# A change to a kernel

A Trainium2 kernel in raw Bass. Each change is traced through the code before it is run; then its result is given, and at the end why.

## The inputs

From the reference program:

~~~python
D_MODEL = 1024
BATCH = 1
SEQ = 512
DEPTH = 2
DEC_BATCH = 8
DEC_SEQ = 1
PAST_LEN = 512
PAGE_SIZE = 128
N_EVEN = (DEPTH + 1) // 2
N_ODD = DEPTH // 2
RMS_EPS = 1e-6
NEG = -1e30
HEAD_DIM = 64
A_HEADS = 8
A_WIDTH = A_HEADS * HEAD_DIM
A_BRANCHES = ((128, 1), (512, 4), (2048, 16))
A_MAX_WINDOW = 2048
A_KEYS = 128
A_BLOCK = 128
POOL_WINDOWS = (2, 4, 8, 16)
POOL_GROUPS = 4
POOL_WIDTH = D_MODEL - A_WIDTH
POOL_GROUP_DIM = POOL_WIDTH // POOL_GROUPS
POOL_HIST = max(POOL_WINDOWS) - 1
EVEN_IN = 3 * A_WIDTH + POOL_WIDTH
EVEN_MIX = A_WIDTH + POOL_WIDTH
GDN_HEADS = 8
GDN_DK = 128
GDN_DV = 128
GDN_QK = GDN_HEADS * GDN_DK
GDN_VW = GDN_HEADS * GDN_DV
GDN_CONV_CH = 2 * GDN_QK + GDN_VW
CONV_WIDTH = 4
GDN_CHUNK = 64
ODD_IN = GDN_CONV_CH + GDN_VW + 2 * GDN_HEADS
FFN_HIDDEN = -(-8 * D_MODEL // (3 * 256)) * 256
kernel_name = 'hybrid_dilated_pool_gdn_decoder_step'
F32 = jnp.float32
~~~

The reference program's inputs, by name, type and shape:

~~~text
x_prompt: float32 [1, 512, 1024]
x_sample: float32 [8, 1, 1024]
state_a_k: float32 [1, 8, 512, 8, 64]
state_a_v: float32 [1, 8, 512, 8, 64]
state_pool: float32 [1, 8, 15, 512]
state_conv: float32 [1, 8, 3, 3072]
state_gdn: float32 [1, 8, 8, 128, 128]
norm_mix: float32 [2, 1024]
norm_ffn: float32 [2, 1024]
w_in_a: float32 [1, 1024, 2048]
w_out_a: float32 [1, 1024, 1024]
w_pool: float32 [1, 4, 128, 128]
pool_scale: float32 [1, 512]
w_in_c: float32 [1, 1024, 4112]
w_conv_c: float32 [1, 4, 3072]
a_log_c: float32 [1, 8]
dt_bias_c: float32 [1, 8]
norm_out_c: float32 [1, 128]
w_out_c: float32 [1, 1024, 1024]
w_ffn_gate: float32 [2, 1024, 2816]
w_ffn_up: float32 [2, 1024, 2816]
w_ffn_down: float32 [2, 2816, 1024]
norm_final: float32 [1024]
~~~

## The kernel

This version passes the check below. Parts that the changes do not touch are left out, as marked.

~~~python
import math
from contextlib import ExitStack
import concourse.bass as bass
import numpy as np
from concourse import mybir
F32 = mybir.dt.float32
F32R = mybir.dt.float32r
ALU = mybir.AluOpType
ACT = mybir.ActivationFunctionType
AX = mybir.AxisListType
P = 128
D_MODEL = 1024
SEQ = 512
NS = 8
T = SEQ + NS
TH = T // 2
KD = D_MODEL // P
# ... lines 18 to 20 left out
PAST = 512
POOL_HIST = 15
POOL_WINDOWS = (2, 4, 8, 16)
QB = SEQ // P
# ... lines 25 to 30 stand in the diff
SLOT = 2048
LEVELS = (1, 2, 4, 8, 16, 32, 64)
EPS = 1e-6
NEG = -1e30
KEYS_A = 128
KEYS_B = 96
KEYS = KEYS_A + KEYS_B + 1
# ... lines 38 to 44 stand in the diff
N_FFN1 = N_OUT_C + KD
N_ALL = N_FFN1 + N_FFN
BLOCK = KD * P
# ... lines 48 to 93 left out
def attention_table():
    d = np.arange(P)[:, None] + 3 * P - np.arange(SEQ)[None, :]
    count = np.vectorize(log_count)(np.arange(-P, SEQ + P + 1))
# ... lines 97 to 109 left out
NORM_ROWS = (0, 2, 1, 3, 4)
class Steps:
    def __init__(self, sem, names):
        self.sem, self.names, self.n = sem, {x: n for n, x in enumerate(names)}, 0
        assert len(self.names) == len(names)
    def at(self, name, turn=0):
        return turn * len(self.names) + self.names[name] + 1
    def all(self, turn=1):
        return turn * len(self.names)
    def done(self, name, instruction):
        assert self.names[name] == self.n % len(self.names), (name, self.n)
        self.n += 1
        instruction.then_inc(self.sem, 1)
def build(nc, a, o):
    ctx = ExitStack()
    with ctx:
        def sem(name):
            return ctx.enter_context(nc.semaphore(name))
        def sb(name, cols, dt=F32, stack=ctx):
            shape = [P, *cols] if isinstance(cols, (list, tuple)) else [P, cols]
            return stack.enter_context(nc.sbuf_tensor(name, shape, dt))
        NL = len(LEVELS)
        xT = sb("xT", [KD, T])
        const = sb("const", C_END)
        par = sb("par", 48)
        wconv = sb("wconv", [CONV, 3 * GH])
        rstd = sb("rstd", T)
        ssum = sb("ssum", T)
        sq = sb("sq", [2, T])
        w_raw = sb("w_raw", [2, BLOCK])
        w_hi = sb("w_hi", [2, BLOCK], F32R)
        w_lo = sb("w_lo", [2, BLOCK], F32R)
        with ExitStack() as s:
            gateT = sb("gateT", [KD, T], F32, s)
        with ExitStack() as s:
# ... lines 145 to 150 stand in the diff
        h_lo = sb("h_lo", [KD, T], F32R)
        with ExitStack() as s:
            x_tok = sb("x_tok", [QB, D_MODEL], F32, s)
# ... lines 154 to 156 left out
        with ExitStack() as s:
# ... lines 158 to 173 left out
            with ExitStack() as s1:
# ... lines 175 to 177 left out
                o_tok = sb("o_tok", [QB, P], F32, s1)
                dec_sel = sb("dec_sel", P, F32, s1)
                att_col = sb("att_col", [2, 4, QB], F32, s1)
            with ExitStack() as s1:
                histT = sb("histT", [4, NS, POOL_HIST], F32, s1)
                cnt = sb("cnt", [4, T], F32, s1)
                wpool = sb("wpool", [4, P], F32, s1)
                run = sb("run", [2, T], F32, s1)
                tail = sb("tail", NS, F32, s1)
                pooled = sb("pooled", [2, T], F32, s1)
        with ExitStack() as s:
            gate_n = sb("gate_n", T, F32, s)
# ... lines 190 to 195 stand in the diff
            delta = sb("delta", G_END, F32, s)
            chist = sb("chist", [3 * GH, NS, CONV - 1], F32, s)
            cprod = sb("cprod", [3 * GH, NS], F32, s)
# ... lines 199 to 204 left out
            with ExitStack() as s1:
                rows = sb("rows", T, F32, s1)
                wab_hi = sb("wab_hi", [KD, P], F32R, s1)
# ... lines 208 to 258 left out
        acc = ctx.enter_context(nc.psum_tensor("acc", [P, 4, 512], F32))
        aux = ctx.enter_context(nc.psum_tensor("aux", [P, 4, 512], F32))
# ... lines 261 to 264 left out
        def apart(engine):
            engine.nop()
        def half_cols(x, n, second=False):
            k = x.rearrange("p c (k two s) -> p (c k) two s", two=2, s=1 << n)
            return k[:, :, 1 if second else 0, :]
        def odd_even(x):
            return x.rearrange("p (g two) m -> p two g m", two=2)
        def kept(n):
            d = 2 * P + (1 << n)
            two = tw[:, 0:2 * d].rearrange("p (two d) -> p two d", two=2)[:, :, 0:2 * P]
# ... lines 275 to 280 stand in the diff
            return aux[:, 2 * pair:2 * pair + 2, 0:TH]
        def gate_rows(h):
            if h < 4:
# ... lines 284 to 287 left out
        def column(tensor, n):
            return tensor[:, n:n + 1] if isinstance(n, int) else tensor[:, bass.ds(n, 1)]
# ... lines 290 to 303 left out
        w_loaded = [sem("w_loaded0"), sem("w_loaded1")]
        w_hi_made, w_lo_made = sem("w_hi_made"), sem("w_lo_made")
        acc_full = sem("acc_full")
# ... lines 307 to 312 stand in the diff
        k_stored = [sem("k_stored0"), sem("k_stored1")]
        delta_in, crow_in, wab_in, acol_in, s_read, s_stored, st_stored, zr_stored = (
            sem(n) for n in ("delta_in", "crow_in", "wab_in", "acol_in", "s_read", "s_stored", "st_stored", "zr_stored"))
        stored = sem("stored")
        copied = sem("copied")
        y_stored = sem("y_stored")
        y_fin_made = sem("y_fin_made")
        up = {e: Steps(sem(f"up_{e}"), n) for e, n in {
# ... lines 321 to 323 left out
        }.items()}
# ... lines 325 to 401 left out
        at = {e: Steps(sem(f"mix_{e}"), n) for e, n in
              {"pe": pe_att, "dve": dve_att, "act": act_att, "pool": pool_att}.items()}
# ... lines 404 to 434 left out
        gate_silu, gate_og, gate_hi, gate_lo = (sem(f"gate_{n}") for n in ("silu", "og", "hi", "lo"))
# ... lines 436 to 441 left out
        def column_blocks(w, k0=0, kt=KD, cols=None):
# ... lines 443 to 446 left out
        def _(sp):
            def load(n, slot, src, kt=KD):
                if not isinstance(n, int) or n >= 2:
                    sp.wait_ge(w_lo_made, n - 1)
                sp.dma_start(w_raw[:, slot, 0:kt * P].rearrange("p (k m) -> p k m", m=P), src).then_inc(w_loaded[slot], 16)
# ... lines 452 to 459 left out
            def cached(dst, src, t, signal):
                keys = src[0, :, :, 2 * t:2 * t + 2].rearrange("b t h d -> t b (h d)")
                sp.dma_start(dst[:, :, 0, :], keys[PAST - KEYS_A:PAST]).then_inc(signal, 16)
                sp.dma_start(dst[0:KEYS_B, :, 1, :], keys[0:PAST - KEYS_A:4]).then_inc(signal, 16)
# ... lines 464 to 487 left out
            cached(cv[0], a["state_a_v"], 2, cv_in[0])
            own_values(1)
            load(N_OUT_A, 0, out_a[0])
            sp.wait_ge(pe_at.sem, pe_at.at("dec_out1"))
            cached(cv[1], a["state_a_v"], 3, cv_in[1])
            own_values(2)
            load(N_OUT_A + 1, 1, out_a[1])
            own_values(3)
            sp.dma_start(o["pool_sample"][0, :, 0:POOL_HIST - 1, :], a["state_pool"][0, :, 1:POOL_HIST, :]).then_inc(copied, 16)
            sp.dma_start(o["conv_sample"][0, :, 0:CONV - 2, :], a["state_conv"][0, :, 1:CONV - 1, :]).then_inc(copied, 16)
            for n in range(2, KD, 1):
# ... lines 499 to 516 stand in the diff
                    k0 += kt
            ffn(0, N_FFN0)
            in_c = column_blocks(w_in_c, cols=4 * QK)
            out_c = column_blocks(w_out_c)
            a_dve, b_dve = ga["dve"], gb["dve"]
            def turn(it, par, b_on=True, ahead=None):
                if not isinstance(it, int) or it:
                    conv_prompt = o["conv_prompt"][0, 0].rearrange("i (r h m) -> h i r m", r=3, m=P)[it - 1]
                    conv_sample = o["conv_sample"][0, :, CONV - 2].rearrange("b (r h m) -> h b r m", r=3, m=P)[it - 1]
                if b_on:
                    gdn_prompt = o["gdn_prompt"][0, 0].rearrange("h k v -> h k v")[it - 2]
                    gdn_sample = o["gdn_sample"][0].rearrange("b h k v -> h k b v")[it - 2]
                    if not isinstance(it, int) or it > 2:
                        sp.wait_ge(s_stored, 16 * (it - 2))
                    sp.dma_start(s_in[:], a["state_gdn"][0].rearrange("b h k v -> h k b v")[it - 2]).then_inc(s_read, 16)
                load(N_IN_C + 3 * it + 2, par, in_c[2 * GH + it])
                if not isinstance(it, int) or it:
                    sp.wait_ge(a_dve.sem, a_dve.at("z_v", it - 1))
                    sp.dma_start(conv_prompt, z_rows[0:3]).then_inc(zr_stored, 16)
                    sp.dma_start(conv_sample, z_rows[3:11]).then_inc(zr_stored, 16)
                load(N_IN_C + 3 * it + 3, 1 - par, ahead[0] if ahead else in_c[it + 1])
                if b_on:
                    sp.wait_ge(b_dve.sem, b_dve.at(f"s{QB - 1}", it - 2))
                    sp.dma_start(gdn_prompt, state[:]).then_inc(st_stored, 16)
                load(N_IN_C + 3 * it + 4, par, ahead[1] if ahead else in_c[GH + it + 1])
                if b_on:
                    sp.wait_ge(b_dve.sem, b_dve.at("s_new", it - 2))
                    sp.dma_start(gdn_sample, s_in[:]).then_inc(s_stored, 16)
            def tail_turn(it, first, second, third):
                gdn_prompt = o["gdn_prompt"][0, 0][it - 2]
                gdn_sample = o["gdn_sample"][0].rearrange("b h k v -> h k b v")[it - 2]
                sp.wait_ge(s_stored, 16 * (it - 2))
# ... lines 549 to 552 left out
                sp.dma_start(o["conv_prompt"][0, 0].rearrange("i (r h m) -> h i r m", r=3, m=P)[it - 1], z_rows[0:3]).then_inc(zr_stored, 16)
                sp.dma_start(o["conv_sample"][0, :, CONV - 2].rearrange("b (r h m) -> h b r m", r=3, m=P)[it - 1], z_rows[3:11]).then_inc(zr_stored, 16)
# ... lines 555 to 557 left out
                sp.dma_start(gdn_prompt, state[:]).then_inc(st_stored, 16)
# ... lines 559 to 561 left out
                sp.dma_start(gdn_sample, s_in[:]).then_inc(s_stored, 16)
# ... lines 563 to 575 left out
            sp.wait_ge(s_stored, 16 * (GH - 1))
# ... lines 577 to 592 left out
            whole, low, high = slice(0, D_MODEL), slice(0, D_MODEL // 2), slice(D_MODEL // 2, D_MODEL)
# ... lines 594 to 602 left out
            sp.wait_ge(stored, 16 * 5)
            for q in range(2):
                sp.wait_ge(k_stored[q], 32)
            sp.wait_ge(copied, 16 * (2 * NS + 2))
            sp.wait_ge(s_stored, 16 * GH)
            sp.wait_ge(st_stored, 16 * GH)
            sp.wait_ge(zr_stored, 32 * GH)
        @block.tensor
        def _(pe):
            def product(n, slot, kt, xh, xl, hi_at=None, lo_at=None):
                if not isinstance(n, int) or n >= 2:
                    pe.wait_ge(acc_read, n - 1)
                pe.wait_ge(w_hi_made, n + 1)
                thirds = ((w_hi, xh, hi_at), (w_hi, xl, lo_at), (w_lo, xh, None))
                late = kt - 1 if hi_at else kt
                runs = [(part, range(late)) for part in range(3)] + [(part, range(late, kt)) for part in range(3)]
                for part, ks in runs:
                    w, x, ready = thirds[part]
                    if part == 2:
                        pe.wait_ge(w_lo_made, n + 1)
                    for k in ks:
                        if ready:
                            pe.wait_ge(*ready(k))
                        for b in range(2):
                            last = nc.tensor.matmul(acc[:, 2 * slot + b, 0:TH], w[:, slot, k * P:(k + 1) * P],
                                                    x[:, k, b * TH:(b + 1) * TH], start=part == 0 and k == 0,
                                                    stop=part == 2 and k == kt - 1)
                last.then_inc(acc_full, 1)
            def product_by_halves(n, slot, kt, xh, xl):
                pe.wait_ge(acc_read, n - 1)
                pe.wait_ge(w_hi_made, n + 1)
                pe.wait_ge(w_lo_made, n + 1)
                for b in range(2):
                    for part, (w, x) in enumerate(((w_hi, xh), (w_hi, xl), (w_lo, xh))):
                        for k in range(kt):
                            last = nc.tensor.matmul(acc[:, 2 * slot + b, 0:TH], w[:, slot, k * P:(k + 1) * P],
                                                    x[:, k, b * TH:(b + 1) * TH], start=part == 0 and k == 0,
                                                    stop=part == 2 and k == kt - 1)
                    if b == 0:
                        fin["pe"].done("half", last)
                last.then_inc(acc_full, 1)
            def norm_sum(k):
                pe.wait_ge(ss_added, KD * k)
                for b in range(2):
                    mm = nc.tensor.matmul(aux[:, b, 0:TH], ones, ssum[:, b * TH:(b + 1) * TH], start=True, stop=True)
# ... lines 648 to 665 stand in the diff
                        product_by_halves(N_ALL - 1, 1, kt, g_hi, g_lo)
                    base += KD
                    g_base += kt
# ... lines 669 to 681 left out
                    U.done("par", nc.tensor.transpose(aux[:, 3, 64:64 + 96], par_rows[0:96, 1], ident[0:96, 0:96]))
# ... lines 683 to 692 left out
            def first_two(part, n, tiles):
# ... lines 694 to 698 left out
                for k in tiles:
                    pe.wait_ge(ready, k + 1)
                    for b in range(2):
                        last = nc.tensor.matmul(acc[:, 2 * n + b, 0:TH], w[:, n, k * P:(k + 1) * P], x[:, k, b * TH:(b + 1) * TH],
                                                start=part == 0 and k == 0, stop=part == 2 and k == KD - 1)
                if part == 2:
                    last.then_inc(acc_full, 1)
# ... lines 706 to 724 left out
            A, dve_at, act_at = at["pe"], at["dve"], at["act"]
            def turn_v(t):
                pe.wait_ge(acc_read, N_V + t + 1)
# ... lines 728 to 785 left out
            def value_sixth(j):
# ... lines 787 to 793 left out
                for k in range(4 * (j % 2), 4 * (j % 2) + 4):
                    for b in range(2):
                        last = nc.tensor.matmul(acc[:, b, 0:TH], w[:, n % 2, k * P:(k + 1) * P], x[:, k, b * TH:(b + 1) * TH],
# ... lines 797 to 805 left out
            def out_part(part, heads, m=0):
                w, x = ((w_hi, g_hi), (w_hi, g_lo), (w_lo, g_hi))[part]
                for k in heads:
                    for b in range(2):
                        last = nc.tensor.matmul(acc[:, 2 * m + b, 0:TH], w[:, m, k * P:(k + 1) * P], x[:, k, b * TH:(b + 1) * TH],
# ... lines 811 to 936 left out
            for part in range(3):
                last = out_part(part, [3])
# ... lines 939 to 941 left out
            for part in range(3):
                last = out_part(part, [3], 1)
# ... lines 944 to 949 left out
            def product_sixth(n, slot, j):
                first = isinstance(n, int) and n == N_IN_C
# ... lines 952 to 957 left out
                for k in range(4 * (j % 2), 4 * (j % 2) + 4):
                    if first and j < 4:
                        pe.wait_ge(*normed(2)["hi_at" if j < 2 else "lo_at"](k))
                    for b in range(2):
                        last = nc.tensor.matmul(acc[:, 2 * slot + b, 0:TH], w[:, slot, k * P:(k + 1) * P],
# ... lines 963 to 1002 left out
            def out_third(m, part, heads):
# ... lines 1004 to 1013 left out
                for k in heads:
                    for b in range(2):
                        last = nc.tensor.matmul(acc[:, 2 * m + b, 0:TH], w[:, m, k * P:(k + 1) * P], x[:, k, b * TH:(b + 1) * TH],
# ... lines 1017 to 1040 left out
            def turn(it, par, g_on, a_on, b_on, c_on):
# ... lines 1042 to 1074 left out
                def pairs(name, bank, at, n, op):
                    for g in range(QB // 2):
                        last = op(aux[:, bank, at + g * n:at + (g + 1) * n], g)
# ... lines 1078 to 1302 left out
            for m in range(2):
# ... lines 1304 to 1306 left out
                for part in (0, 2, 1):
                    last = out_third(m, part, [GH - 1])
# ... lines 1309 to 1325 left out
            pe.wait_ge(rstd_made, 4)
# ... lines 1327 to 1332 left out
            Z.done("sums", nc.tensor.matmul(acc[:, 2, 2 * QB:2 * QB + 2], s_tok[:, 0], ones[:, 0:2], start=True, stop=True))
# ... lines 1334 to 1337 left out
            pe.wait_ge(acc_read, N_ALL)
# ... lines 1339 to 1343 left out
        def _(act):
            def convert(n, slot, turn, kt=KD):
                act.wait_ge(w_loaded[slot], 16 * turn + 16)
                if not isinstance(n, int) or n >= 2:
                    act.wait_ge(acc_full, n - 1)
                nc.scalar.activation(w_hi[:, slot, 0:kt * P], w_raw[:, slot, 0:kt * P], ACT.Copy).then_inc(w_hi_made, 1)
            def gamma(k, m):
                return column(par, KD * NORM_ROWS[k] + m)
            def norm_tile(k, m, slot, x_sem, x_at):
# ... lines 1353 to 1359 left out
                if k < 4:
                    nc.scalar.activation(h_hi[:, m], xT[:, m], ACT.Copy, scale=gamma(k, m)).then_inc(h_hi_made, 1)
                if k and not final:
                    nc.scalar.activation(sq[:, slot], xT[:, m], ACT.Square).then_inc(sq_made, 1)
                if k == 4:
                    nc.scalar.activation(y_fin[:, m], xT[:, m], ACT.Copy, scale=gamma(k, m)).then_inc(y_fin_made, 1)
            def norm_factor(k):
                nc.scalar.preload_act_table_set("natural_log_exp_and_others")
                act.wait_ge(ss_full, k + 1)
                nc.scalar.activation(halves(rstd), auxv(0), ACT.Ln, bias=eps_col, scale=1.0 / D_MODEL).then_inc(ln_made, 1)
                act.wait_ge(ln_made, k + 1)
                nc.scalar.activation(rstd[:], rstd[:], ACT.Exp, scale=-0.5).then_inc(rstd_made, 1)
            def ffn(k, base, g_base):
# ... lines 1373 to 1394 stand in the diff
                            for s in range(2):
                                convert(base + 2 * i + s + 1, 1 - s, base // 2 + i + s)
                    else:
                        convert(base + 1, 1, base // 2, kt)
                        with act.Fori(0, KD // 2 - 1) as i:
                            for s in range(2):
                                convert(base + 2 * i + s + 2, s, base // 2 + i + 1, kt)
                                norm_tile(k + 1, 2 * i + s, s, acc_read, base + 2 * i + s + 1)
                        if base + KD < N_ALL:
                            convert(base + KD, 0, (base + KD) // 2)
                        for s in range(2):
                            norm_tile(k + 1, KD - 2 + s, s, acc_read, base + KD - 1 + s)
                    base += KD
# ... lines 1408 to 1435 left out
            nc.scalar.activation(rstd[:, SEQ:T], aux[:, 1, 0:NS], ACT.Ln, bias=eps_col, scale=1.0 / D_MODEL).then_inc(ln_made, 1)
            act.wait_ge(ln_made, 1)
            nc.scalar.activation(rstd[:], rstd[:], ACT.Exp, scale=-0.5).then_inc(rstd_made, 1)
            A, pe_at, dve_at = at["act"], at["pe"], at["dve"]
            def keep_k(x):
                act.wait_ge(pe_at.sem, pe_at.at(f"k_turned{x}"))
                if x >= 2:
                    act.wait_ge(k_stored[x % 2], 16)
# ... lines 1444 to 1507 left out
            act.wait_ge(pre_dve.sem, pre_dve.at("sp"))
# ... lines 1509 to 1536 left out
            def turn(it, par, base, g_on, a_on, b_on, c_on):
# ... lines 1538 to 1564 left out
                def silu(stage, name, h, out):
# ... lines 1566 to 1731 left out
            act.wait_ge(Z.sem, Z.at("rstd"))
# ... lines 1733 to 1737 left out
        def _(dve):
            def convert(n, slot, kt=KD):
                dve.wait_ge(w_hi_made, n + 1)
                nc.vector.tensor_tensor(w_lo[:, slot, 0:kt * P], w_raw[:, slot, 0:kt * P], w_hi[:, slot, 0:kt * P].bitcast(F32),
                                        ALU.subtract).then_inc(w_lo_made, 1)
            def norm_tile(k, m, x_sem=None, x_at=None):
# ... lines 1744 to 1746 left out
                nc.vector.scalar_tensor_tensor(h_lo[:, m], xT[:, m], column(par, KD * NORM_ROWS[k] + m), h_hi[:, m].bitcast(F32),
                                               ALU.mult, ALU.subtract).then_inc(h_lo_made, 1)
            def add_to_stream(n, m, slot):
# ... lines 1750 to 1752 left out
                dve.wait_ge(acc_full, n + 1)
                nc.vector.tensor_tensor(halves(xT[:, m]), accv(slot), halves(xT[:, m]), ALU.add).then_inc(acc_read, 1)
            def add_last(m, slot):
                Z, half = fin["dve"], (slice(0, TH), slice(TH, T))
# ... lines 1757 to 1763 left out
                dve.wait_ge(fin["pe"].sem, fin["pe"].at("half"))
                Z.done("add_a", nc.vector.tensor_tensor(xT[:, m, half[0]], acc[:, 2 * slot, 0:TH], xT[:, m, half[0]], ALU.add))
                squares(0, [(Z.sem, Z.at("add_a")), (ss_added, KD * 4 - 2)])
                dve.wait_ge(acc_full, N_ALL)
                nc.vector.tensor_tensor(xT[:, m, half[1]], acc[:, 2 * slot + 1, 0:TH], xT[:, m, half[1]], ALU.add).then_inc(acc_read, 1)
                squares(1, [(acc_read, N_ALL)])
# ... lines 1770 to 1774 left out
            def scaled(out, n, slot):
                dve.wait_ge(acc_full, n + 1)
                nc.vector.tensor_tensor(halves(out), accv(slot), halves(rstd), ALU.mult).then_inc(acc_read, 1)
# ... lines 1778 to 1801 stand in the diff
                            for s in range(2):
                                convert(base + 2 * i + s + 1, 1 - s)
                                add_to_stream(base + 2 * i + s, 2 * i + s, s)
                    else:
                        convert(base + 1, 1, kt)
                        with dve.Fori(0, KD // 2 - 1) as i:
                            for s in range(2):
                                add_to_stream(base + 2 * i + s, 2 * i + s, s)
                                convert(base + 2 * i + s + 2, s, kt)
                                norm_tile(k + 1, 2 * i + s)
                        for s in range(2):
                            add_to_stream(base + KD - 2 + s, KD - 2 + s, s)
                            if s == 0 and base + KD < N_ALL:
                                convert(base + KD, 0)
                            norm_tile(k + 1, KD - 2 + s)
                    base += KD
            U, upe = up["dve"], up["pe"]
            dve.wait_ge(upe.sem, upe.at("par"))
            U.done("par", nc.vector.tensor_copy(par[:, 0:45], aux[:, 3, 0:45]))
# ... lines 1821 to 1831 left out
            dve.wait_ge(rstd_made, 1)
            A, pe_at, act_at, pool_at = at["dve"], at["pe"], at["act"], at["pool"]
# ... lines 1834 to 2038 left out
            R.done("sp", nc.vector.scalar_tensor_tensor(abt[0:104, 2], abt[0:104, 0], 0.0, abt[0:104, 1], ALU.max, ALU.add))
# ... lines 2040 to 2077 left out
            def turn(it, par, g_on, a_on, b_on, c_on):
# ... lines 2079 to 2104 left out
                def level(n):
# ... lines 2106 to 2110 left out
                    new = aux[:, 0, P:2 * P].rearrange("p (k s) -> p k s", s=1 << n)
# ... lines 2112 to 2164 left out
                if a_on:
                    wait(ga["pe"], "u0", ha)
                    new = blocks(aux[:, 0, 2 * P:])
# ... lines 2168 to 2361 left out
            dve.wait_ge(za.sem, za.at("rstd"))
# ... lines 2363 to 2368 left out
        def _(pool):
            def add_squares(k):
# ... lines 2371 to 2373 left out
                def add(i, slots=2):
                    for s in range(slots):
# ... lines 2376 to 2379 left out
                        nc.gpsimd.tensor_tensor(ssum[:], ssum[:], sq[:, s], ALU.add).then_inc(ss_added, 1)
# ... lines 2381 to 2384 left out
            A, up_dve, pe_at, dve_at, act_at = at["pool"], up["dve"], at["pe"], at["dve"], at["act"]
# ... lines 2386 to 2397 left out
            for g in range(4):
                pool.wait_ge(acc_read, g + 1)
                src = zT[:, 12 + g]
                for n in range(g + 1):
# ... lines 2402 to 2405 left out
                    src = dst
# ... lines 2407 to 2411 left out
                A.done(f"pool{g}", nc.gpsimd.tensor_tensor(pooled[:, g % 2, 0:SEQ], mean[:, 0:SEQ], zT[:, 12 + g, 0:SEQ], ALU.subtract))
                pool.wait_ge(A.sem, A.at(f"pool{g}"))
            pool.wait_ge(dve_at.sem, dve_at.at("u_kept"))
            pool.dma_start(o["pool_prompt"][0, 0], u_tok[0:POOL_HIST]).then_inc(stored, 16)
            pool.dma_start(o["pool_sample"][0, :, POOL_HIST - 1, :], u_tok[POOL_HIST:POOL_HIST + NS]).then_inc(stored, 16)
            for t in range(4):
                pool.wait_ge(act_at.sem, act_at.at(f"k_kept{t}"))
                pool.dma_start(o["a_k_prompt"][0, 0].rearrange("(b p) h d -> p b (h d)", p=P)[:, :, t * P:(t + 1) * P],
                               k_stage[:, t % 2]).then_inc(k_stored[t % 2], 16)
            pool.wait_ge(dve_at.sem, dve_at.at("z_k3"))
            pool.dma_start(o["a_k_sample"][0].rearrange("b t h d -> b t (h d)")[:, PAST], z_tok[0:NS, 0]).then_inc(stored, 16)
            pool.wait_ge(dve_at.sem, dve_at.at("z_v3"))
# ... lines 2424 to 2434 stand in the diff
            R.done("wab_zero", nc.gpsimd.memset(wab_pad[:], 0.0))
            R.done("acol_zero", nc.gpsimd.memset(acol[:], 0.0))
            pool.wait_ge(R.sem, R.at("acol_zero"))
# ... lines 2438 to 2450 left out
            pool.wait_ge(acc_read, N_IN_C)
            pool.wait_ge(g_lo_made, FT)
# ... lines 2453 to 2488 left out
            with pool.Fori(2, GH) as it:
                turn(it, True, True)
            turn(GH, True, True)
# ... lines 2492 to 2497 stand in the diff
    "a_k_prompt": (1, 1, 512, 8, 64), "a_v_prompt": (1, 1, 512, 8, 64),
    "pool_prompt": (1, 1, 15, 512), "conv_prompt": (1, 1, 3, 3072), "gdn_prompt": (1, 1, 8, 128, 128),
    "a_k_sample": (1, 8, 513, 8, 64), "a_v_sample": (1, 8, 513, 8, 64),
    "pool_sample": (1, 8, 15, 512), "conv_sample": (1, 8, 3, 3072), "gdn_sample": (1, 8, 8, 128, 128),
}
def kernel(**inputs):
# ... lines 2504 to 2507 left out
    arrays = {name: _np.ascontiguousarray(x) for name, x in inputs.items()}
# ... lines 2509 to 2520 left out
~~~

## The check

Each version is built for the chip and then run in the instruction-level simulator with its race detector on. The run must end, and the outputs must be finite and agree with the reference within bounds. A version can fail by a data race, a semaphore race, a deadlock, NaN or inf, wrong values, a read of memory that it has not written, or a refusal by the build. The simulator fills memory that was never written with NaN and refuses most reads of bytes that still belong to an earlier tile.

## Change 1, to the kernel above

~~~diff
--- before.py
+++ after.py
@@ -25,6 +25,10 @@
 FFN = 2816
 FT = FFN // P
 PARTS = (8, 8, 6)
+PLAIN = 4
+PAIRS = FT - PLAIN
+HALF = KD // 2
+FACTORS = 7
 GH = 8
 CONV = 4
 QK = GH * P
@@ -38,7 +42,7 @@
 N_IN_A = 0
 N_OUT_A = N_IN_A + 16
 N_FFN0 = N_OUT_A + KD
-N_FFN = 2 * FT + KD * len(PARTS)
+N_FFN = 2 * PLAIN + KD * len(PARTS)
 N_IN_C = N_FFN0 + N_FFN
 N_GATE = N_IN_C + 3 * GH
 N_OUT_C = N_GATE + GH
@@ -145,6 +149,11 @@
             ck0 = sb("ck0", 4 * T, F32, s)
             sb("ck_gap", 4 * T, F32, s)
             ck1 = sb("ck1", 4 * T, F32, s)
+        with ExitStack() as s:
+            hn = []
+            for x in range(2):
+                sb(f"hn_gap{x}", HALF * T, F32, s)
+                hn.append(sb(f"hn{x}", [HALF, T], F32, s))
         g_hi = sb("g_hi", [KD, T], F32R)
         g_lo = sb("g_lo", [KD, T], F32R)
         h_hi = sb("h_hi", [KD, T], F32R)
@@ -190,6 +199,13 @@
             gate_s = sb("gate_s", T, F32, s)
             up_n = sb("up_n", T, F32, s)
             gu = sb("gu", T, F32, s)
+            b_hi = sb("b_hi", [FACTORS, HALF, TH], F32R, s)
+            with ExitStack() as s1:
+                t_raw = sb("t_raw", [FACTORS, HALF, TH], F32, s1)
+            b_lo = sb("b_lo", [FACTORS, HALF, TH], F32R, s)
+            p_raw = sb("p_raw", [2, 2, BLOCK], F32, s)
+            p_sum = sb("p_sum", [4, HALF * P], F32, s)
+            snap = sb("snap", [3, TH], F32, s)
         with ExitStack() as s:
             zc = sb("zc", [3, CONV - 1 + T], F32, s)
             y = sb("y", [3, T], F32, s)
@@ -275,6 +291,14 @@
             return two.rearrange("p two (k x s) -> p two k x s", x=2, s=1 << n)[:, :, :, 0].rearrange("p two k s -> p k two s")
         def blocks(x):
             return x.rearrange("p (c m) -> p c m", m=P)
+        f_hi, f_lo = (x[:].rearrange("p k t -> p (k t)")[:, 0:FACTORS * HALF * P].rearrange("p (f c) -> p f c", f=FACTORS) for x in (h_hi, h_lo))
+        def whole_h(k_half, t_half):
+            return hn[k_half][:, :, t_half * TH:(t_half + 1) * TH]
+        def factor_source(r, f):
+            if f in (1, 2, 4, 5):
+                return p_sum[:, (1, 2, 4, 5).index(f)]
+            side, half = {0: (0, 0), 3: (0, 1), 6: (1, 1)}[f]
+            return p_raw[:, r, side, half * HALF * P:(half + 1) * HALF * P]
         def accv(slot):
             return acc[:, 2 * slot:2 * slot + 2, 0:TH]
         def auxv(pair):
@@ -307,6 +331,14 @@
         acc_read = sem("acc_read")
         h_hi_made, h_lo_made, sq_made, ss_added = (sem(n) for n in ("h_hi_made", "h_lo_made", "sq_made", "ss_added"))
         ss_clear, ss_full, ln_made, rstd_made = (sem(n) for n in ("ss_clear", "ss_full", "ln_made", "rstd_made"))
+        hn_made, tt_made, bh_made, bl_made = (sem(n) for n in ("hn_made", "tt_made", "bh_made", "bl_made"))
+        pair_in = [sem("pair_in0"), sem("pair_in1")]
+        sum_made, fhi_made, flo_made, pair_full = (sem(n) for n in ("sum_made", "fhi_made", "flo_made", "pair_full"))
+        B_ORDER = (0, 3, 5, 1, 2, 4, 6)
+        pairs = {e: Steps(sem(f"pairs_{e}"), n) for e, n in {
+            "act": ["p1", "q", "u3", "silu"],
+            "dve": ["u4", "c11", "c22", "c12", "gu0", "gu1"],
+        }.items()}
         silu_made, gu_made, g_hi_made, g_lo_made = (sem(n) for n in ("silu_made", "gu_made", "g_hi_made", "g_lo_made"))
         ck_in = [sem("ck_in0"), sem("ck_in1")]
         cv_in = [sem("cv_in0"), sem("cv_in1")]
@@ -499,18 +531,49 @@
                 load(N_OUT_A + n, n % 2, out_a[n])
             def ffn(layer, base):
                 gate, upw = column_blocks(a["w_ffn_gate"][layer]), column_blocks(a["w_ffn_up"][layer])
-                k0 = 0
+                def pair_load(j, r):
+                    n = layer * PAIRS + j
+                    if not isinstance(n, int) or n >= 2:
+                        sp.wait_ge(flo_made, FACTORS * (n - 1))
+                    for side, w in enumerate((gate, upw)):
+                        sp.dma_start(p_raw[:, r, side].rearrange("p (k m) -> p k m", m=P), w[j + PLAIN]).then_inc(pair_in[r], 16)
+                def copy(old, new, i):
+                    if layer == 0:
+                        sp.dma_start(o[new][0].rearrange("b t h d -> b t (h d)")[:, 0:PAST][i],
+                                     a[old][0].rearrange("b t h d -> b t (h d)")[i]).then_inc(copied, 16)
+                for i in range(PLAIN):
+                    load(base + 2 * i, 0, gate[i])
+                    load(base + 2 * i + 1, 1, upw[i])
+                    if i == 1:
+                        if layer == 0:
+                            for q in range(2):
+                                sp.wait_ge(k_stored[q], 32)
+                            sp.wait_ge(stored, 16 * 5)
+                        else:
+                            sp.wait_ge(s_stored, 16 * GH)
+                            sp.wait_ge(st_stored, 16 * GH)
+                            sp.wait_ge(zr_stored, 32 * GH)
+                        sp.wait_ge(rstd_made, 2 * layer + 2)
+                        pair_load(0, 0)
+                        pair_load(1, 1)
+                    copy("state_a_k", "a_k_sample", i)
+                base += 2 * PLAIN
+                k0, j, end = 0, 2, -PLAIN
                 for part, kt in enumerate(PARTS):
-                    with sp.Fori(0, kt) as i:
-                        load(base + 2 * i, 0, gate[i + k0])
-                        load(base + 2 * i + 1, 1, upw[i + k0])
-                        if layer == 0 and part < 2:
-                            old, new = (("state_a_k", "a_k_sample"), ("state_a_v", "a_v_sample"))[part]
-                            sp.dma_start(o[new][0].rearrange("b t h d -> b t (h d)")[:, 0:PAST][i],
-                                         a[old][0].rearrange("b t h d -> b t (h d)")[i]).then_inc(copied, 16)
-                    base += 2 * kt
+                    end += kt
                     down = column_blocks(a["w_ffn_down"][layer], k0, kt)
-                    with sp.Fori(0, KD // 2) as i:
+                    for s in range(2):
+                        load(base + s, s, down[s], kt)
+                    count = min(end + 2, PAIRS) - j
+                    with sp.Fori(0, count // 2) as i:
+                        for s in range(2):
+                            pair_load(j + 2 * i + s, s)
+                            if part == 0:
+                                copy("state_a_k", "a_k_sample", PLAIN + 2 * i + s)
+                            if part == 1:
+                                copy("state_a_v", "a_v_sample", 2 * i + s)
+                    j += count
+                    with sp.Fori(1, KD // 2) as i:
                         for s in range(2):
                             load(base + 2 * i + s, s, down[2 * i + s], kt)
                     base += KD
@@ -648,18 +711,61 @@
                 mm.then_inc(ss_full, 1)
             def normed(k):
                 return {"hi_at": lambda kt: (h_hi_made, KD * k + kt + 1), "lo_at": lambda kt: (h_lo_made, KD * k + kt + 1)}
+            def pair(j, r, base, layer):
+                def factor(f, bank, first):
+                    if isinstance(j, int) and j % PAIRS == 0:
+                        pe.wait_ge(bh_made, FACTORS * layer + B_ORDER.index(f) + 1)
+                        pe.wait_ge(bl_made, FACTORS * layer + B_ORDER.index(f) + 1)
+                    pe.wait_ge(fhi_made, FACTORS * j + f + 1)
+                    for part, (w, x) in enumerate(((f_hi, b_hi), (f_hi, b_lo), (f_lo, b_hi))):
+                        if part == 2:
+                            pe.wait_ge(flo_made, FACTORS * j + f + 1)
+                        for k in range(HALF):
+                            last = nc.tensor.matmul(bank[:, 0:TH], w[:, f, k * P:(k + 1) * P], x[:, f, k], start=first and part == 0 and k == 0,
+                                                    stop=part == 2 and k == HALF - 1, skip_group_check=True)
+                    last.then_inc(pair_full, 1)
+                z, b, c, d = acc[:, 2 * r], acc[:, 2 * r + 1], aux[:, 2 * r], aux[:, 2 * r + 1]
+                dve_at, act_at = pairs["dve"], pairs["act"]
+                pe.wait_ge(acc_read, base - 1 + r)
+                if isinstance(j, int) and j % PAIRS < 2:
+                    pe.wait_ge(rstd_made, 2 * layer + 2)
+                if not isinstance(j, int) or j >= 2:
+                    pe.wait_ge(dve_at.sem, dve_at.at("gu0", j - 2))
+                factor(0, z, True)
+                factor(1, c, True)
+                pe.wait_ge(act_at.sem, act_at.at("p1", j))
+                factor(2, z, False)
+                factor(3, b, True)
+                pe.wait_ge(act_at.sem, act_at.at("q", j))
+                factor(4, z, False)
+                factor(5, d, True)
+                pe.wait_ge(act_at.sem, act_at.at("u3", j))
+                factor(6, z, False)
             def ffn(k, base, g_base):
                 product(base, 0, KD, h_hi, h_lo, **normed(k))
                 norm_sum(k)
                 product(base + 1, 1, KD, h_hi, h_lo)
+                with pe.Fori(1, PLAIN) as i:
+                    product(base + 2 * i, 0, KD, h_hi, h_lo)
+                    product(base + 2 * i + 1, 1, KD, h_hi, h_lo)
+                base += 2 * PLAIN
+                layer = g_base // FT
+                j = layer * PAIRS
                 for part, kt in enumerate(PARTS):
-                    with pe.Fori(0 if part else 1, kt) as i:
-                        product(base + 2 * i, 0, KD, h_hi, h_lo)
-                        product(base + 2 * i + 1, 1, KD, h_hi, h_lo)
-                    base += 2 * kt
+                    if part == 0:
+                        for x in range(kt - PLAIN):
+                            pair(j + x, x % 2, base, layer)
+                        j += kt - PLAIN
+                    else:
+                        with pe.Fori(0, kt // 2) as i:
+                            for s in range(2):
+                                pair(j + 2 * i + s, s, base, layer)
+                        j += kt
                     final = base + KD == N_ALL
+                    pe.wait_ge(pairs["dve"].sem, pairs["dve"].at("gu0", j - 2))
                     with pe.Fori(0, KD // 2 - 1 if final else KD // 2) as i:
                         product(base + 2 * i, 0, kt, g_hi, g_lo, lambda j: (g_hi_made, g_base + j + 1), lambda j: (g_lo_made, g_base + j + 1))
+                        pe.wait_ge(pairs["dve"].sem, pairs["dve"].at("gu0", j - 1))
                         product(base + 2 * i + 1, 1, kt, g_hi, g_lo)
                     if final:
                         product(N_ALL - 2, 0, kt, g_hi, g_lo)
@@ -1373,22 +1479,80 @@
                 convert(base + 1, 1, base // 2)
                 norm_factor(k)
                 nc.scalar.preload_act_table_set("silu_and_others")
+                layer = g_base // FT
+                pair_dve = pairs["dve"]
+                def factor_high(j, r, turn, f):
+                    if f in (1, 2, 4, 5):
+                        act.wait_ge(sum_made, 4 * j + (1, 2, 4, 5).index(f) + 1)
+                    else:
+                        act.wait_ge(pair_in[r], 32 * turn + 32)
+                    nc.scalar.activation(f_hi[:, f], factor_source(r, f), ACT.Copy).then_inc(fhi_made, 1)
+                def keep(name, j, x, r, count, read):
+                    act.wait_ge(pair_full, FACTORS * j + count)
+                    if not isinstance(j, int) or j:
+                        act.wait_ge(pair_dve.sem, pair_dve.at(read, j - 1))
+                    pairs["act"].done(name, nc.scalar.activation(snap[:, x], acc[:, 2 * r, 0:TH], ACT.Copy))
+                def pair(j, r, turn, i, g, more=True):
+                    def after(f):
+                        if more:
+                            act.wait_ge(pair_full, FACTORS * j + f + 1)
+                            factor_high(j + 1, 1 - r, turn + r, f)
+                    keep("p1", j, 0, r, 1, "c11")
+                    after(0)
+                    after(1)
+                    keep("q", j, 1, r, 3, "c12")
+                    after(2)
+                    after(3)
+                    keep("u3", j, 2, r, 5, "c22")
+                    after(4)
+                    after(5)
+                    act.wait_ge(pair_dve.sem, pair_dve.at("c12", j))
+                    pairs["act"].done("silu", nc.scalar.activation(gate_s[:], gate_n[:], ACT.Silu))
+                    after(6)
+                    act.wait_ge(pair_dve.sem, pair_dve.at("gu1", j))
+                    apart(act)
+                    nc.scalar.activation(g_hi[:, i], gu[:], ACT.Copy).then_inc(g_hi_made, 1)
+                def operand_high(f, src):
+                    nc.scalar.activation(b_hi[:, f], src, ACT.Copy).then_inc(bh_made, 1)
+                for i in range(PLAIN):
+                    n, done = base + 2 * i, PLAIN * layer + i + 1
+                    if i:
+                        convert(n + 1, 1, base // 2 + i)
+                    act.wait_ge(acc_read, n + 1)
+                    nc.scalar.activation(gate_s[:], gate_n[:], ACT.Silu).then_inc(silu_made, 1)
+                    convert(n + 2, 0, base // 2 + i + 1)
+                    if i == PLAIN - 1:
+                        act.wait_ge(acc_full, base + 2 * PLAIN)
+                        for f in range(FACTORS):
+                            factor_high(layer * PAIRS, 0, layer * PAIRS // 2, f)
+                    act.wait_ge(gu_made, done)
+                    apart(act)
+                    nc.scalar.activation(g_hi[:, i], gu[:], ACT.Copy).then_inc(g_hi_made, 1)
+                    if i == 1:
+                        act.wait_ge(hn_made, KD * (layer + 1))
+                        for f, k_half, t_half in ((0, 0, 0), (3, 1, 0), (5, 1, 1)):
+                            operand_high(f, whole_h(k_half, t_half))
+                    if i == 2:
+                        for x, f in enumerate((1, 2, 4, 6)):
+                            act.wait_ge(tt_made, 4 * layer + x + 1)
+                            operand_high(f, t_raw[:, f])
+                base += 2 * PLAIN
+                j = layer * PAIRS
                 for part, kt in enumerate(PARTS):
-                    def gate_up(i, converted=False):
-                        n = base + 2 * i
-                        if not converted:
-                            convert(n + 1, 1, base // 2 + i)
-                        act.wait_ge(acc_read, n + 1)
-                        nc.scalar.activation(gate_s[:], gate_n[:], ACT.Silu).then_inc(silu_made, 1)
-                        convert(n + 2, 0, base // 2 + i + 1)
-                        act.wait_ge(gu_made, g_base + i + 1)
-                        apart(act)
-                        nc.scalar.activation(g_hi[:, i], gu[:], ACT.Copy).then_inc(g_hi_made, 1)
                     if part == 0:
-                        gate_up(0, True)
-                    with act.Fori(0 if part else 1, kt) as i:
-                        gate_up(i)
-                    base += 2 * kt
+                        for i in range(PLAIN, kt):
+                            x = j + i - PLAIN
+                            pair(x, x % 2, x // 2, i, g_base + i)
+                        j += kt - PLAIN
+                    else:
+                        last = part == len(PARTS) - 1
+                        with act.Fori(0, kt // 2 - 1 if last else kt // 2) as i:
+                            for s in range(2):
+                                pair(j + 2 * i + s, s, j // 2 + i, 2 * i + s, g_base + 2 * i + s)
+                        if last:
+                            for s in range(2):
+                                pair(j + kt - 2 + s, s, (j + kt - 2) // 2, kt - 2 + s, g_base + kt - 2 + s, s == 0)
+                        j += kt
                     g_base += kt
                     if part < 2:
                         with act.Fori(0, KD // 2) as i:
@@ -1778,24 +1942,85 @@
             def ffn(k, base, g_base):
                 convert(base + 1, 1)
                 dve.wait_ge(rstd_made, k + 1)
+                layer = g_base // FT
+                V, pair_act = pairs["dve"], pairs["act"]
+                def factor_low(j, r, f):
+                    dve.wait_ge(fhi_made, FACTORS * j + f + 1)
+                    nc.vector.tensor_tensor(f_lo[:, f], factor_source(r, f), f_hi[:, f].bitcast(F32), ALU.subtract).then_inc(flo_made, 1)
+                def pair(j, r, i, g, more=True):
+                    z, b, c, d = acc[:, 2 * r, 0:TH], acc[:, 2 * r + 1, 0:TH], aux[:, 2 * r, 0:TH], aux[:, 2 * r + 1, 0:TH]
+                    first, second = slice(0, TH), slice(TH, T)
+                    def low(f):
+                        if more:
+                            factor_low(j + 1, 1 - r, f)
+                    low(0)
+                    low(1)
+                    dve.wait_ge(pair_act.sem, pair_act.at("q", j))
+                    V.done("u4", nc.vector.tensor_tensor(snap[:, 1], c, snap[:, 1], ALU.add))
+                    low(2)
+                    dve.wait_ge(pair_full, FACTORS * j + 4)
+                    V.done("c11", nc.vector.tensor_tensor(gate_n[:, first], b, snap[:, 0], ALU.add))
+                    low(3)
+                    dve.wait_ge(pair_act.sem, pair_act.at("u3", j))
+                    V.done("c22", nc.vector.tensor_tensor(up_n[:, second], c, snap[:, 2], ALU.add))
+                    low(4)
+                    dve.wait_ge(pair_full, FACTORS * j + 6)
+                    dve.wait_ge(V.sem, V.at("u4", j))
+                    V.done("c12", nc.vector.tensor_tensor(gate_n[:, second], d, snap[:, 1], ALU.add))
+                    low(5)
+                    dve.wait_ge(pair_act.sem, pair_act.at("silu", j))
+                    dve.wait_ge(pair_full, FACTORS * j + 7)
+                    V.done("gu0", nc.vector.tensor_tensor(gu[:, first], z, gate_s[:, first], ALU.mult))
+                    dve.wait_ge(V.sem, V.at("c22", j))
+                    V.done("gu1", nc.vector.tensor_tensor(gu[:, second], up_n[:, second], gate_s[:, second], ALU.mult))
+                    low(6)
+                    dve.wait_ge(g_hi_made, g + 1)
+                    nc.vector.tensor_tensor(g_lo[:, i], gu[:], g_hi[:, i].bitcast(F32), ALU.subtract).then_inc(g_lo_made, 1)
+                def operand_low(f, src):
+                    dve.wait_ge(bh_made, FACTORS * layer + B_ORDER.index(f) + 1)
+                    nc.vector.tensor_tensor(b_lo[:, f], src, b_hi[:, f].bitcast(F32), ALU.subtract).then_inc(bl_made, 1)
+                for i in range(PLAIN):
+                    n, done = base + 2 * i, PLAIN * layer + i + 1
+                    if i:
+                        convert(n + 1, 1)
+                    scaled(gate_n, n, 0)
+                    convert(n + 2, 0)
+                    scaled(up_n, n + 1, 1)
+                    dve.wait_ge(silu_made, done)
+                    dve.wait_ge(acc_read, n + 2)
+                    nc.vector.tensor_tensor(gu[:], up_n[:], gate_s[:], ALU.mult).then_inc(gu_made, 1)
+                    if i == PLAIN - 1:
+                        for f in range(FACTORS):
+                            factor_low(layer * PAIRS, 0, f)
+                    dve.wait_ge(g_hi_made, g_base + i + 1)
+                    nc.vector.tensor_tensor(g_lo[:, i], gu[:], g_hi[:, i].bitcast(F32), ALU.subtract).then_inc(g_lo_made, 1)
+                    if i == 0:
+                        for m in range(KD):
+                            nc.vector.scalar_tensor_tensor(hn[m // HALF][:, m % HALF], xT[:, m], column(par, KD * NORM_ROWS[k] + m), rstd[:], ALU.mult, ALU.mult).then_inc(hn_made, 1)
+                    if i == 1:
+                        for f, k_half, t_half in ((0, 0, 0), (3, 1, 0), (5, 1, 1)):
+                            operand_low(f, whole_h(k_half, t_half))
+                    if i == 2:
+                        for f, count in ((1, 2), (2, 4), (4, 3), (6, 4)):
+                            dve.wait_ge(tt_made, 4 * layer + count)
+                            operand_low(f, t_raw[:, f])
+                base += 2 * PLAIN
+                j = layer * PAIRS
                 for part, kt in enumerate(PARTS):
-                    def gate_up(i, converted=False):
-                        n, g = base + 2 * i, g_base + i
-                        if not converted:
-                            convert(n + 1, 1)
-                        scaled(gate_n, n, 0)
-                        convert(n + 2, 0)
-                        scaled(up_n, n + 1, 1)
-                        dve.wait_ge(silu_made, g + 1)
-                        dve.wait_ge(acc_read, n + 2)
-                        nc.vector.tensor_tensor(gu[:], up_n[:], gate_s[:], ALU.mult).then_inc(gu_made, 1)
-                        dve.wait_ge(g_hi_made, g + 1)
-                        nc.vector.tensor_tensor(g_lo[:, i], gu[:], g_hi[:, i].bitcast(F32), ALU.subtract).then_inc(g_lo_made, 1)
                     if part == 0:
-                        gate_up(0, True)
-                    with dve.Fori(0 if part else 1, kt) as i:
-                        gate_up(i)
-                    base += 2 * kt
+                        for i in range(PLAIN, kt):
+                            x = j + i - PLAIN
+                            pair(x, x % 2, i, g_base + i)
+                        j += kt - PLAIN
+                    else:
+                        last = part == len(PARTS) - 1
+                        with dve.Fori(0, kt // 2 - 1 if last else kt // 2) as i:
+                            for s in range(2):
+                                pair(j + 2 * i + s, s, 2 * i + s, g_base + 2 * i + s)
+                        if last:
+                            for s in range(2):
+                                pair(j + kt - 2 + s, s, kt - 2 + s, g_base + kt - 2 + s, s == 0)
+                        j += kt
                     g_base += kt
                     if part < 2:
                         with dve.Fori(0, KD // 2) as i:
@@ -2424,11 +2649,39 @@
             pool.dma_start(o["a_v_prompt"][0, 0].rearrange("(b p) h d -> p b (h d)", p=P), v_tok[:]).then_inc(stored, 16)
             pool.dma_start(o["a_v_sample"][0].rearrange("b t h d -> b t (h d)")[:, PAST], z_tok[0:NS, 1]).then_inc(stored, 16)
             add_squares(1)
+            def ffn(layer):
+                pool.wait_ge(hn_made, KD * (layer + 1))
+                t1, t2, t3, t4 = (t_raw[:, f] for f in (1, 2, 4, 6))
+                for x, (out, left, right) in enumerate(((t1, whole_h(0, 1), whole_h(0, 0)), (t2, whole_h(1, 1), t1),
+                                                        (t3, whole_h(1, 1), whole_h(0, 1)), (t4, whole_h(1, 0), t2))):
+                    if x in (1, 3):
+                        pool.wait_ge(tt_made, 4 * layer + x)
+                    nc.gpsimd.tensor_tensor(out, left, right, ALU.subtract).then_inc(tt_made, 1)
+                def sums(j, r, turn):
+                    a11, a12, a21, a22 = (p_raw[:, r, side, half * HALF * P:(half + 1) * HALF * P] for side in range(2) for half in range(2))
+                    s1, s2, s3, s4 = (p_sum[:, x] for x in range(4))
+                    pool.wait_ge(pair_in[r], 32 * turn + 32)
+                    for x, (out, left, right, op, f) in enumerate(((s1, a21, a22, ALU.add, 1), (s2, s1, a11, ALU.subtract, 2),
+                                                                   (s3, a11, a21, ALU.subtract, 4), (s4, a12, s2, ALU.subtract, 5))):
+                        if not isinstance(j, int) or j:
+                            pool.wait_ge(flo_made, FACTORS * (j - 1) + f + 1)
+                        if x in (1, 3):
+                            pool.wait_ge(sum_made, 4 * j + x)
+                        nc.gpsimd.tensor_tensor(out, left, right, op).then_inc(sum_made, 1)
+                j0 = layer * PAIRS
+                for x in range(2):
+                    sums(j0 + x, x, j0 // 2)
+                with pool.Fori(1, PAIRS // 2) as i:
+                    for s in range(2):
+                        sums(j0 + 2 * i + s, s, j0 // 2 + i)
             R = pre["pool"]
             pool.wait_ge(acc_full, N_OUT_A + 1)
             for q in range(2):
                 pool.wait_ge(k_stored[q], 32)
             pool.wait_ge(stored, 16 * 5)
+            ffn(0)
+            pool.wait_ge(pairs["dve"].sem, pairs["dve"].at("gu1", PAIRS - 1))
+            pool.wait_ge(g_lo_made, FT)
             pool.dma_start(delta[:], a["delta_table"]).then_inc(delta_in, 16)
             pool.dma_start(crow[0:3 * NS], a["state_conv"][0].rearrange("b i c -> (b i) c")).then_inc(crow_in, 16)
             pool.dma_start(wab_raw[:], w_in_c[:, 4 * QK:].rearrange("(k p) m -> p k m", p=P)).then_inc(wab_in, 16)
@@ -2492,6 +2745,7 @@
             pool.wait_ge(gate_lo, GH)
             turn(GH + 1, False, True)
             add_squares(3)
+            ffn(1)
             add_squares(4)
 _OUTS = {
     "y_prompt": (1, 512, 1024), "y_sample": (8, 1, 1024),
~~~

### Trace

1. Hunks in order.
   - Constants: PLAIN=4, PAIRS=18, HALF=4, FACTORS=7; N_FFN becomes 8+24=32.
   - `hn` stack: two gaps and two [4,520] buffers.
   - FFN stack: b_hi, t_raw (closed), b_lo, p_raw, p_sum, snap.
   - Views: f_hi/f_lo over h_hi/h_lo, whole_h, factor_source.
   - Semaphores: hn/tt/bh/bl, pair_in, sum/fhi/flo, pair_full, pairs Steps.
   - SP: pair_load, copies, new load order.
   - PE: pair(), banks acc 2r, 2r+1 and aux 2r, 2r+1.
   - ACT, DVE and Pool: their shares of a pair. Pool also defers the delta/crow/wab DMAs.

2. Algebra. The sums are s1=a21+a22, s2=s1-a11, s3=a11-a21, s4=a12-s2; t1=B12-B11, t2=B22-t1, t3=B22-B12, t4=B21-t2. The z bank takes f0, f2, f4, f6: a11·B11 + s2·t2 + s3·t3 + a22·t4. The sign in t4 makes this C21, up over the first half; `gu0` multiplies z by gate_s first. c11 = a12·B21 + p1 is gate first. c22 = s1·t1 + u3 is up second. c12 = s4·B22 + u4 is gate second. rstd is already inside hn. The values are right.

3. hn aliasing. A slot is 2080 bytes, so hn0 sits at 8320..16640, slots 4..7 of g_hi, and hn1 at 24960..33280, slots 4..7 of g_lo. Plain tiles write slots 0..3. Does pair 0 overwrite slot 4 too early? ACT has waited tt_made 4 of the layer, and its g_hi write follows gu1, after every DVE operand_low. Closed.

4. b_lo over t_raw. Both are 7·4·260·4=29120 bytes at one address, and equal f means equal bytes. Slots 0, 3, 5 of t_raw are unused. Slot 1 is overwritten after tt_made 2 (t2 has read t1), slot 2 after 4, slot 4 after 3, slot 6 after 4, each after bh_made. B_ORDER (0,3,5,1,2,4,6) matches both issue orders. Closed.

5. f_hi over h_hi: 3584 of 4160 columns. ACT waits `acc_full, base + 2 * PLAIN`, so every plain product has read h_hi. Later tiles wait `pair_full, FACTORS * j + f + 1`; PE's own flo wait makes that cover DVE's read. norm_tile of the next norm follows part-2 down products, behind all pairs on PE. Closed.

6. SP trips. Plain loads pairs 0, 1. Part 0: count=min(6,18)-2=4, pairs 2..5. Part 1: 14-6=8, pairs 6..13. Part 2: 18-14=4, pairs 14..17. pair_load(5) waits flo 28, pair 3's factors, made in DVE pair 2. pair_load(13) waits 84, made in pair 10. Pair 17 waits 112, made in pair 14. Pair 12 is in memory before pair 11 needs its factors. Copies: k 4+4, v 8, total 2·NS. No cycle.

7. pair_in. Each pair adds 32. ACT's turn+r: pair 0 asks slot 1 turn 0; pair 1 asks slot 0 turn 1. Layer 1 begins at turn 9. The reload waits all flo of the slot's previous tenant. No increment can substitute for another.

8. convert at kt. Plain i=3 converts base+8, now down[0]. At the end of part 1, convert(base+KD,0) reads 8 blocks where load wrote 6. The last two hold older initialised weights that product(kt=6) never uses. Finite and harmless.

9. One pair by hand. PE f0→z, f1→c, waits p1; ACT copies z after pair_full 1. f2→z, f3→b, waits q; f4→z, f5→d, waits u3; f6→z. DVE reads c after q, b after count 4, d after 6, z after 7. No bank is written while read. Accumulation with start=False continues over set written-bits; the PSUM page of the Trainium skill permits a synchronised mid-group read. Pair j+2 waits gu0 of j, the fifth DVE step, after all reads of b, c, d. Down products wait gu0 of j-2 and j-1. PE also waits rstd_made before overwriting aux sums.

10. Crossing of ACT and DVE. DVE low(4) needs ACT after(4), issued before ACT waits c12; low(6) needs after(6), issued before ACT waits gu1. Snap slots wait c11, c12, c22 of j-1. gu RAW is closed by g_hi_made, which follows gu1. Last pair has more=False on both engines. Pool runs 2+16=18 sums, and s2 and s4 wait their sources. No deadlock.

11. New FFN space against old DMAs, layer 0. Does ACT write b_hi slot 0 while k_stage or z_tok is being stored? At i=1 ACT first converts base+4, whose load SP issues after k_stored and stored waits. That orders the write. Pool has the explicit waits.

12. Layer 1: Pool writes t_raw after `hn_made` 16 only. DVE makes hn at i=0, before SP's s_stored, st_stored and zr_stored waits at i=1. t_raw lies at 37440..66560 of its stack. If s_in, state or z_rows lie in slots 1, 2, 4 or 6 and the last stores are otherwise unordered, this is a race. Their placement is left out, as are lines on SP between; no printed line decides it.

13. Deferred Pool DMAs. They wait gu1 of pair 17 and g_lo_made 22, covering PE's b_hi/b_lo reads and the gu reads. Whether a consumer of delta_in stands before ffn(0) on another engine is not printed; the gate rows need norm 2, after the FFN.

14. Space. FFN stack: 8320+29120+29120+16384+8192+3120=94256. Printed persistent buffers: 16640+192+384+2080+2080+4160+24576+66560=116672. The sum is 210928 against about 208 KiB in the SBUF page's table, leaving about 1,900 bytes for const, whose C_END is left out. Tight, not shown to overflow.

15. Operands. Pool touches SBUF only; each DVE op has at most one PSUM input; ACT copies PSUM to SBUF. Shapes [P,4,260], [P,512], [P,260] agree.

16. Weighing. No printed line yields a certain fault. The riskiest access is Pool's layer-1 t_raw write (step 12), ordered by hn_made; next is the space total. The forecast is a pass, with a race and a space refusal as the residual risks.

Verdict before the run: it passes the check (chance of passing: 66 in 100).

### Result

The version passed the check.

## Why change 1 passed

A near version failed with a data race:

~~~text
RaceCondition: Single-core race (core 0)
READ(snap) without proper synchronization with prior op WRITE(snap) which is DVE instruction #332, but this READ is only synchronized with DVE instructions through #327.
Prior Instruction I-13206 : DVE TensorTensor wait:S[pairs_act]>=2 out=[dt.float32@snap_set+260:[[780, 128], [1, 260]]] in=[dt.float32@aux_set:[[2048, 128], [1, 260]], dt.float32@snap_set+260:[[780, 128], [1, 260]]] op=AluOpType.add  update:S[pairs_dve]++1
[cut]
~~~

From that version to this one:

~~~diff
--- before.py
+++ after.py
@@ -1966,4 +1966,5 @@
                     low(4)
                     dve.wait_ge(pair_full, FACTORS * j + 6)
+                    dve.wait_ge(V.sem, V.at("u4", j))
                     V.done("c12", nc.vector.tensor_tensor(gate_n[:, second], d, snap[:, 1], ALU.add))
                     low(5)
@@ -1971,4 +1972,5 @@
                     dve.wait_ge(pair_full, FACTORS * j + 7)
                     V.done("gu0", nc.vector.tensor_tensor(gu[:, first], z, gate_s[:, first], ALU.mult))
+                    dve.wait_ge(V.sem, V.at("c22", j))
                     V.done("gu1", nc.vector.tensor_tensor(gu[:, second], up_n[:, second], gate_s[:, second], ALU.mult))
                     low(6)
~~~

The easiest place to break is DVE's own read-after-write inside `pair`. `u4` writes `snap[:, 1]` and `c12` reads it later on the same engine; `c22` writes `up_n[:, second]` and `gu1` reads it. In this version `dve.wait_ge(V.sem, V.at("u4", j))` orders the first pair; `dve.wait_ge(V.sem, V.at("c22", j))` stands before the second, which DVE's wait for `silu` already orders, since ACT issues `silu` after waiting `c12`.

The near version lacks both waits. Its message prints the writer: `snap_set+260`, DVE TensorTensor, `wait:S[pairs_act]>=2`, update of `pairs_dve`. That is `u4` of pair 0. The reader is not printed; `c12` is the likely one, synchronized only through DVE #327 while the write is #332. The wait on `pair_full` ahead of `c12` carries PE progress and does not prove `u4` complete. A race on `up_n` alone was not run.

The deciding rule, from the message, is that program order on DVE does not count as synchronization. The vector page agrees that the DRAIN does not make a same-engine read-after-write safe, but says one intervening DVE op removed the staleness it measured. Here `c11` and `c22` stand between, so a chip may not show the fault; not run.

The trace in hindsight. The forecast was right. Step 10 came nearest, checking snap reuse across pairs and `gu`, but no step tests `u4` to `c12` or `c22` to `gu1`, the two places where the near version lacks its waits.

Step 8 is false in "At the end of part 1, convert(base+KD,0)": that line stands only in the last part's branch. At the end of part 1 `convert(base + 2 * i + s + 1, 1 - s` with i=3, s=1 reads the 8 blocks.

Steps 12, 13 and 14 left doubts on unprinted lines: the layer-1 `t_raw` write, the consumers of `delta_in`, and the size of `const`. The pass settles all three for the build and the simulator. The recounted sums of 94256, 116672 and 210928 hold.

To carry over. When a change splits one engine's work into a chain through SBUF, list each value that engine both writes and later reads, and find what covers it: a wait on its own semaphore, an explicit drain, or a wait on another engine's count that was made after that engine waited for the value, as `g_hi_made` follows `gu1`; other waits on other engines' counts may not cover it.
